# A change to a kernel

A Trainium2 kernel in Tile. Each change is traced through the code before it is run; then its result is given, and at the end why.

## The inputs

From the reference program:

~~~python
D_MODEL = 1024
BATCH = 1
SEQ = 512
DEPTH = 1
N_MEM = 256
GRID_W = 64
EPS = 1e-6
ATT_HEADS = 8
ATT_KV_HEADS = 2
ATT_HEAD_DIM = 64
ATT_Q_DIM = ATT_HEADS * ATT_HEAD_DIM
ATT_KV_DIM = ATT_KV_HEADS * ATT_HEAD_DIM
ATT_BLOCK = 128
ROPE_THETA = 10000.0
ROPE_PAIRS_PER_AXIS = ATT_HEAD_DIM // 4
HG_HEADS = 4
HG_HEAD_K = 128
HG_HEAD_V = 128
HG_KEY_DIM = HG_HEADS * HG_HEAD_K
HG_VAL_DIM = HG_HEADS * HG_HEAD_V
HG_CHUNK = 32
MIX_WIDTH = ATT_Q_DIM + HG_VAL_DIM
IN_SPLITS = (ATT_Q_DIM, ATT_KV_DIM, ATT_KV_DIM, HG_KEY_DIM, HG_KEY_DIM, HG_KEY_DIM, HG_VAL_DIM, HG_VAL_DIM)
N_IN = ATT_Q_DIM + 2 * ATT_KV_DIM + 3 * HG_KEY_DIM + 2 * HG_VAL_DIM
X_HEADS = 4
X_HEAD_DIM = D_MODEL // X_HEADS
D_FF = 2816
CONV_W = 3
kernel_name = "hymba_axial_gqa_hgrn2_sandwich_convffn"
_drawn_inputs = setup_inputs
def setup_inputs(seed: int = 0) -> dict:
    key = jax.random.key(seed)
    ks = jax.random.split(key, 22)
    f32 = jnp.float32
    L = DEPTH
    def nrm(k, shape, scale):
        return jax.random.normal(k, shape, f32) * scale
    def gain(k, shape):
        return 1.0 + nrm(k, shape, 0.05)
    return {
        "x": nrm(ks[0], (BATCH, SEQ, D_MODEL), 1.0),
        "mem": nrm(ks[1], (BATCH, N_MEM, D_MODEL), 1.0),
        "pre_mix_g": gain(ks[2], (L, D_MODEL)),
        "w_in": nrm(ks[3], (L, D_MODEL, N_IN), D_MODEL ** -0.5),
        "q_norm_g": gain(ks[4], (L, ATT_HEAD_DIM)),
        "k_norm_g": gain(ks[5], (L, ATT_HEAD_DIM)),
        "hg_lb": nrm(ks[6], (2, L + 1, HG_KEY_DIM), 0.5),
        "hg_out_norm_g": gain(ks[7], (L, HG_HEAD_V)),
        "w_out": nrm(ks[8], (L, MIX_WIDTH, D_MODEL), MIX_WIDTH ** -0.5),
        "post_mix_g": gain(ks[9], (L, D_MODEL)),
        "pre_x_g": gain(ks[10], (L, D_MODEL)),
        "mem_norm_g": gain(ks[11], (L, D_MODEL)),
        "w_xq": nrm(ks[12], (L, D_MODEL, D_MODEL), D_MODEL ** -0.5),
        "w_xkv": nrm(ks[13], (L, D_MODEL, 2 * D_MODEL), D_MODEL ** -0.5),
        "w_xo": nrm(ks[14], (L, D_MODEL, D_MODEL), D_MODEL ** -0.5),
        "post_x_g": gain(ks[15], (L, D_MODEL)),
        "pre_ffn_g": gain(ks[16], (L, D_MODEL)),
        "w_up": nrm(ks[17], (L, D_MODEL, 2 * D_FF), D_MODEL ** -0.5),
        "conv_w": nrm(ks[18], (L, CONV_W, 2 * D_FF), CONV_W ** -0.5),
        "conv_b": nrm(ks[19], (L, 2 * D_FF), 0.02),
        "w_down": nrm(ks[20], (L, D_FF, D_MODEL), D_FF ** -0.5),
        "post_ffn_g": gain(ks[21], (L, D_MODEL)),
    }
def setup_inputs(seed=0):
    import zlib
    import numpy as np
    out = dict(_drawn_inputs(seed))
    spreads = {}
    factors = {'q_norm_g': 8.0, 'k_norm_g': 8.0, 'conv_b': 4.099, 'hg_lb': 2.879}
    for name, (base, spread) in spreads.items():
        noise = np.random.default_rng([zlib.crc32(name.encode()), seed]).standard_normal(out[name].shape)
        drawn = base * np.exp(spread * noise) if base else spread * noise
        out[name] = jnp.asarray(drawn.astype(out[name].dtype))
    for name, factor in factors.items():
        out[name] = (out[name] * factor).astype(out[name].dtype)
    return out
~~~

## The kernel

This version passes the check below. Parts that the changes do not touch are left out, as marked.

~~~python
from collections import deque
from contextlib import ExitStack
import numpy as np
import concourse.bass as bass
import concourse.tile as tile
from concourse import mybir
F32 = mybir.dt.float32
F32R = mybir.dt.float32r
BF16 = mybir.dt.bfloat16
U8 = mybir.dt.uint8
ACT = mybir.ActivationFunctionType
ALU = mybir.AluOpType
AX = mybir.AxisListType
PSUM = bass.MemoryType.PSUM
P = 128
D = 1024
T = 512
NB = T // P
KC = D // P
M = 256
MB = M // P
FF = 2816
NF = FF // P
EPS = 1e-6
UP_S = (6, 8, 10, 12, 14, 16, 18)
N_MIX, N_WHOLE = 66, 110 - 2 * len(UP_S)
N_DOWN = N_WHOLE + 4 * len(UP_S)
N_UNITS = N_DOWN + 42
NP = NF // 2
GROUPS = ((0, 4), (4, 8), (8, NP))
PRODUCTS = (("w11", "b"), ("t2", "s"), ("t1", "c"), ("w22", "o"), ("t3", "s"), ("t4", "c"), ("w21", "b"))
SUMS = (("t1", "w11", "w12"), ("t3", "w22", "w12"), ("t2", "w22", "t1"), ("t4", "w21", "t2"))
BLOCKS = ("w11", "w12", "w21", "w22")
UP_PRODUCTS = (("w11", 0), ("w22", 1), ("t2", 0), ("w21", 1), ("t3", 1), ("t1", 0), ("t4", 0))
LAY_AHEAD, LOAD_AHEAD = 3, (7, 5)
SIDES_AT = (19, 20)
LOW_FROM = {"diag": 0, "side": 512}
SEEDS_AT = frozenset(range(28, 46)) | frozenset(range(60, 66))
ADDS_AT = frozenset(range(56, 62))
NEG_GROUP = frozenset((p, 1) for p in (2, 5, 6))
AHEAD = 3
HOLD_BLOCK = 4
TURN_STEP, MEM_TURN, UP_TURN = 0, (0, 4), (0, 2)
NEG_SCALAR = frozenset(range(9, 33))
NEG_POOL = frozenset(range(33, 42))
CORE_SHARE, ATT_LEAD = 53.0, 4.0
CORE_WIDE, CORE_END = 8.0, 4.5
KEY_TURNS = {1: (0, 1), 2: (2, 3)}
WARM, SPREAD_STEP = 4, 2
LEVELS = (1, 2, 4, 8, 16, 32, 64)
ASK = 3
MIX_ORDER = (0, 2, 3, 1)
TMP_BUFS = {'ta': 4, 'th': 4, 'tq': 3}
def pat(t, off, dims):
    a = t[:]
    return bass.AP(tensor=a.tensor, offset=a.offset + off, ap=[list(a.ap[0])] + [list(d) for d in dims])
class Act:
    def __init__(self, hi, lo):
        self.hi, self.lo = hi, lo
    def get(self, kc, sl):
        n = next(h for h in self.hi if h is not None).shape[1]
        return self.hi[kc // n][:, kc % n, sl], self.lo[kc // n][:, kc % n, sl]
clock, stuck = [0.0], [False]
def pace(us):
    end = clock[0] + us
    while clock[0] < end and not stuck[0]:
        yield None
def weave(*streams, late=(), until=None):
    live = [[g, 0.0, float(total)] for g, total in streams]
    while live:
        live.sort(key=lambda s: s[1] / s[2])
        for i, s in enumerate(live):
            try:
                step = next(s[0])
            except StopIteration:
                live.remove(s)
                if s[0] is until:
                    return
                break
            if step is None and s[0] in late and i + 1 < len(live):
                s[1] = max(s[1], live[i + 1][1] / live[i + 1][2] * s[2])
            if step is not None:
                s[1] += step
                clock[0] += step
                stuck[0] = False
                break
        else:
            if stuck[0]:
                raise RuntimeError("no stream can go on")
            stuck[0] = True
def layer(tc, io, out):
    nc = tc.nc
    ctx = ExitStack()
    pool = lambda name, **k: ctx.enter_context(tc.tile_pool(name=name, **k))
# ... lines 95 to 98 left out
    wp = pool("wp", bufs=4)
    b8 = pool("b8", bufs=16)
    t4 = pool("t4", bufs=2)
    t2 = pool("t2", bufs=4)
    vp = pool("vp", bufs=1)
    dram = pool("dram", bufs=1, space=bass.MemoryType.DRAM)
    def small():
        return sm.tile([P, 16], F32, name="small", tag="small")
    def bank(tag):
        return ps.tile([P, 512], F32, name="ps_" + tag, tag=tag)
    def big(shape, dt=F32):
        return b8.tile(shape, dt, name="big", tag="big")
    def tmp2(shape=(P, 512), dt=F32, tag="ta"):
        return t2.tile(list(shape), dt, name="tmp2", tag=tag, bufs=TMP_BUFS[tag])
    def tmp4(shape, dt=F32):
        return t4.tile(shape, dt, name="tmp4", tag="tmp4")
    def split(hi, lo, src, eng=None):
        nc.scalar.copy(hi, src)
        (eng or nc.vector).tensor_sub(lo, src, hi.bitcast(F32))
    def split_scaled(hi, lo, src, factor):
        nc.scalar.mul(hi, src, factor)
        nc.vector.scalar_tensor_tensor(out=lo, in0=src, scalar=factor, in1=hi.bitcast(F32), op0=ALU.mult,
                                       op1=ALU.subtract)
    def half(c):
        return slice(c * 512, c * 512 + 512)
    pending, last_pow, last_mm = deque(), [None], [None]
    issued, loaded, taken, last_load, last_low, rooms = [0], [0], [0], [None], [None], [0]
    sums, pair_sums = {}, {}
    def weight_block(name, cols):
        if name in BLOCKS:
            return io["wd"][BLOCKS.index(name)][:, cols]
        return sums[name][cols.start // 1024][:, :cols.stop - cols.start]
    def width(u):
        return slice(u * 1024, min(u * 1024 + 1024, NP * 512))
    plan = [("w", i) for i in range(N_MIX)]
    whole, adds_at = N_MIX, set(ADDS_AT)
    for i in range(NF):
        if i in UP_S:
            plan += [(kind, UP_S.index(i)) for kind in ("diag", "side", "sums", "last")]
        else:
            if i >= 2:
                adds_at.update((len(plan), len(plan) + (i - 1 not in UP_S)))
            plan += [("w", whole), ("w", whole + 1)]
            whole += 2
    assert len(plan) == N_DOWN and whole == N_WHOLE
    spare = [None]
    def raw_room(i):
        if i < N_DOWN:
            rooms[0] += 1
            if rooms[0] % 4 >= 2 and i >= N_MIX + 6:
                return tmp4([P, 1024])
            return rawp.tile([P, 1024], F32, name="raw", tag="raw")
        k = (i - N_DOWN) % 4
        if k < 2:
            return rawp.tile([P, 1024], F32, name="raw", tag="raw")
        if k == 2:
            spare[0] = big([P, 2, 1024])
        return spare[0][:, k - 2, :]
    def source(i):
        kind, n = plan[i]
        return io["w"][n] if kind == "w" else io["wu"][n, ("diag", "side").index(kind)]
    def load_w():
        i = loaded[0]
        loaded[0] += 1
        if i >= N_DOWN:
            p, u = divmod(i - N_DOWN, 6)
            cols = width(u)
            raw = raw_room(i)[:, :cols.stop - cols.start]
            src = weight_block(PRODUCTS[p][0], cols)
        else:
            if plan[i][0] in ("sums", "last"):
                return None
            raw = raw_room(i)
            src = source(i)
        last_load[0] = nc.sync.dma_start(raw, src).ins
        return raw
    def add_blocks(kind, raw, ahead):
        if kind == "diag":
            both = vp.tile([P, 1024], F32, name="both", tag="vv")
            mid = ahead[:, :512]
            with tc.issue_after(last_low[0]):
                nc.vector.tensor_tensor(out=both.rearrange("p (a n) -> p a n", a=2),
                                        in0=raw.rearrange("p (a n) -> p a n", a=2),
                                        in1=mid[:, None, :].to_broadcast([P, 2, 512]), op=ALU.add)
            nc.vector.tensor_add(mid, both[:, :512], raw[:, half(1)])
            pair_sums["sums"] = both
        elif kind == "side":
            pair_sums["last"] = tmp2(tag="tq")
            nc.vector.tensor_add(pair_sums["last"], raw[:, :512], raw[:, half(1)])
    raws = deque()
    def issue():
        i = issued[0]
        issued[0] += 1
        raw = raws.popleft() if raws else load_w()
        kind = plan[i][0] if i < N_DOWN else "w"
        if kind == "diag" and not raws:
            raws.append(load_w())
        if raw is None:
            raw = pair_sums[kind]
        wh = wp.tile([P, 1024], F32R, name="wh", tag="wh")
        wl = wp.tile([P, 1024], F32R, name="wl", tag="wl")
        if raw.shape[1] < 1024:
            wh, wl = wh[:, :raw.shape[1]], wl[:, :raw.shape[1]]
        by_dma = 0 if i in NEG_SCALAR or i in NEG_POOL else LOW_FROM.get(kind, raw.shape[1])
        nc.scalar.copy(wh, raw)
        if by_dma:
            last_low[0] = nc.vector.tensor_sub(wl[:, :by_dma], raw[:, :by_dma], wh[:, :by_dma].bitcast(F32)).ins
        if by_dma < raw.shape[1]:
            if i in NEG_POOL:
                nc.gpsimd.tensor_scalar(wl, wh.bitcast(F32), -1.0, 0.0, op0=ALU.mult, op1=ALU.add)
            else:
                nc.scalar.mul(wl[:, by_dma:], wh[:, by_dma:].bitcast(F32), -1.0)
            nc.gpsimd.dma_start(wl[:, by_dma:], source(i)[:, by_dma:], accum_op=ALU.add)
        add_blocks(kind, raw, raws[0] if raws else None)
        pending.append((wh, wl))
        if i in SEEDS_AT:
            seeds.popleft()()
        if i in adds_at and adds:
            with tc.issue_after(nc.gpsimd.tensor_copy(mark, wl[:, 0:1].bitcast(F32)).ins):
                adds.popleft()()
    seeds, adds = deque(), deque()
    def plan_sums(out_name, first_name, second_name, u):
        n = width(u).stop - width(u).start
        def seed():
            t = dram.tile([P, n + 32], F32, name="sum_%s_%d" % (out_name, u), tag="sum_%s_%d" % (out_name, u))[:, :n]
            sums.setdefault(out_name, []).append(t)
            with tc.issue_after(last_load[0]):
                nc.sync.dma_start(t, weight_block(first_name, width(u)))
        seeds.append(seed)
        adds.append(lambda: nc.gpsimd.dma_start(sums[out_name][u], weight_block(second_name, width(u)),
                                                accum_op=ALU.add))
    for names in SUMS:
        for u in range(6):
            plan_sums(*names, u)
    hold = [N_UNITS]
    def issue_ahead():
        while issued[0] < min(hold[0], taken[0] + AHEAD):
            issue()
        while N_MIX + 4 <= taken[0] and loaded[0] < min(N_UNITS, taken[0] + LOAD_AHEAD[loaded[0] >= N_DOWN]):
            raws.append(load_w())
    def unit(n):
        taken[0] += 1
        issue_ahead()
        wh, wl = pending.popleft()
        return wh.rearrange("p (k n) -> p k n", k=n), wl.rearrange("p (k n) -> p k n", k=n)
    def take():
        taken[0] += 1
        issue_ahead()
        return pending.popleft()
    def mm3(o, a, b, start, stop, again=False):
        nc.tensor.matmul(o, a[0], b[0], start=start, stop=False, skip_group_check=again)
        nc.tensor.matmul(o, a[0], b[1], start=False, stop=False, skip_group_check=again)
        last_mm[0] = nc.tensor.matmul(o, a[1], b[0], start=False, stop=stop, skip_group_check=again).ins
    def blk(b):
        return slice(b * P, (b + 1) * P)
    def rows_bc(src, n):
        return src[None, :].to_broadcast([P, n])
    def gains(*names, eng=None):
        g = big([P, 2, D])
        for i, name in enumerate(names):
            (eng or nc.gpsimd).dma_start(g[:, i, :], rows_bc(io[name], D))
        return [g[:, i, :] for i in range(len(names))]
    def rstd_of(ss, n, width, r=None):
        r = small() if r is None else r
        nc.gpsimd.tensor_scalar(r[:, :n], ss, 1.0 / width, EPS, op0=ALU.mult, op1=ALU.add)
        last_pow[0] = nc.gpsimd.tensor_tensor(out=r[:, :n], in0=r[:, :n], in1=nhalf[:, :n], op=ALU.pow).ins
        return r
    R = 8
    def rstd_part(ss, i, last):
        nc.gpsimd.tensor_scalar(ss[:, i + 4:i + 5], ss[:, i:i + 1], 1.0 / D, ss[:, i + 3:i + 4] if i else EPS,
                                op0=ALU.mult, op1=ALU.add)
        if last:
            last_pow[0] = nc.gpsimd.tensor_tensor(out=ss[:, R:R + 1], in0=ss[:, i + 4:i + 5], in1=nhalf[:, 0:1],
                                                  op=ALU.pow).ins
    def scale_rows(xb, r, g, h, c):
        nc.vector.scalar_tensor_tensor(out=h[:, half(c)], in0=xb[:, half(c)], scalar=r, in1=g[:, half(c)],
                                       op0=ALU.mult, op1=ALU.mult)
    def turn_in(h, act, b, tags):
        for c in range(2):
            o = bank(tags[c]).rearrange("p (k n) -> p k n", k=4)
            for k in range(4):
                nc.tensor.transpose(o[:, k, :], h[:, blk(c * 4 + k)], ident)
            hi, lo = act.hi, act.lo
            if len(hi) == 2:
                split(hi[c][:, :, blk(b)], lo[c][:, :, blk(b)], o)
            else:
                split(hi[0][:, c * 4:c * 4 + 4, blk(b)], lo[0][:, c * 4:c * 4 + 4, blk(b)], o)
    def row_rstd(xb, h):
        ss = small()
        nc.scalar.activation(h, xb, ACT.Square, accum_out=ss[:, 0:1])
        return rstd_of(ss[:, 0:1], 1, D)[:, 0:1]
    def residual_part(ss, y, g, i, cols, last, tag="ta"):
        n = cols.stop - cols.start
        yg = tmp2(tag=tag)[:, :n]
        nc.scalar.activation(yg, y, ACT.Square, accum_out=ss[:, i:i + 1])
        rstd_part(ss, i, last)
        nc.vector.tensor_mul(yg, y, g[:, cols])
        return yg, cols
    def residual_add(ss, part, xb):
        yg, cols = part
        nc.vector.scalar_tensor_tensor(out=xb[:, cols], in0=yg, scalar=ss[:, R:R + 1], in1=xb[:, cols],
                                       op0=ALU.mult, op1=ALU.add)
    def between(x, g_post, g_pre, act):
        def first(b, y):
            ss = small()
            return ss, residual_part(ss, y, g_post, 0, half(0), False, "th")
        def second(b, got, y):
            h = tmp4([P, D])
            ss = small()
            got = got[0], (got[1], residual_part(got[0], y, g_post, 1, half(1), True))
            for c in range(2):
                residual_add(got[0], got[1][c], x[b])
                nc.scalar.activation(h[:, half(c)], x[b][:, half(c)], ACT.Square, accum_out=ss[:, c:c + 1])
                rstd_part(ss, c, c == 1)
            for c in range(2):
                scale_rows(x[b], ss[:, R:R + 1], g_pre, h, c)
            return lambda: turn_in(h, act, b, y_tags[0][b] + y_tags[1][b])
        return first, second
    def new_act():
        return Act([big([P, 4, T], F32R) for _ in range(2)], [big([P, 4, T], F32R) for _ in range(2)])
    def room_x():
        xt = [big([P, 2, D]) for _ in range(2)]
        return [xt[b // 2][:, b % 2, :] for b in range(NB)]
    def load_x():
        x = room_x()
        for b in range(NB):
            nc.sync.dma_start(x[b], io["x"][blk(b), :])
        return x
    MM = 0.216
    def proj_fm(act, n, tag, use):
        o = bank(tag)
        w = unit(8)
        for kc in range(8):
            mm3(o[:, :n], (w[0][:, kc, :], w[1][:, kc, :]), act.get(kc, slice(0, n)), kc == 0, kc == 7)
            if kc % 2 and kc < 7:
                yield 6 * MM * n / 512
        use(o)
        yield 6 * MM * n / 512
    def proj_tm(act, tags, use, n=512):
        o = [bank(t) for t in tags]
        nk = 1024 // n
        for j in range(8 // nk):
            w = unit(nk)
            for b in range(len(tags)):
                for k in range(nk):
                    kc = nk * j + k
                    mm3(o[b][:, :n], act.get(kc, blk(b)), (w[0][:, k, :], w[1][:, k, :]), kc == 0, kc == 7)
                if kc == 7:
                    use(b, o[b])
                yield 3 * nk * MM * n / 512
    y_tags = ("b", "b", "c", "c"), ("s", "s", "o", "o")
    def res_step(o, act, b, j, w, first, last):
        for k in range(2):
            mm3(o, act.get(2 * j + k, blk(b)), (w[0][:, k, :], w[1][:, k, :]), first and k == 0, last and k == 1)
    def res_first(act, order, ready):
        y0 = [bank(t) for t in y_tags[0]]
        for i, j in enumerate(order):
            while not ready(j):
                yield None
            w = unit(2)
            for b in range(NB):
                res_step(y0[b], act, b, j, w, i == 0, i == 3)
                yield 6 * MM
        return y0
    def res_second(act, order, y0, done):
        y1 = [bank(t) for t in y_tags[1]]
        hold[0] = taken[0] + 4
        ws = [unit(2) for _ in range(4)]
        got = [done[0](b, y0[b]) for b in range(NB)]
        turns = deque()
        for b in range(NB + 1):
            for i, j in enumerate(order):
                if b < NB:
                    res_step(y1[b], act, b, j, ws[i], i == 0, i == 3)
                if 1 < b < NB and i == TURN_STEP:
                    turns.popleft()()
            if b:
                turns.append(done[1](b - 1, got[b - 1], y1[b - 1]))
            if b == HOLD_BLOCK:
                hold[0] = N_UNITS
                issue_ahead()
        return turns
    def drain(g):
        for _ in g:
            pass
    ident = const.tile([P, P], F32, name="ident")
    gcol = const.tile([P, KC], F32, name="gcol")
    parity = const.tile([P, P + 2], F32R, name="parity")
    nhalf = const.tile([P, 16], F32, name="nhalf")
    mark = const.tile([P, 1], F32, name="mark")
# ... lines 389 to 396 left out
    def load_xt(kc, n):
        nc.sync.dma_start(xt[kc // 4][:, kc % 4:kc % 4 + n, :], io["xt"][:, kc:kc + n, :])
    raw = rawp.tile([P, 1024], F32, name="raw", tag="raw")
# ... lines 400 to 402 left out
    loaded[0] = 1
# ... lines 404 to 409 left out
    for _ in range(WARM):
        nc.tensor.matmul(warm_ps[:, :256], ones, warm[:, :256], start=True, stop=True)
    hT = new_act()
    after = []
    def split_x(kc):
        src = xt[kc // 4][:, kc % 4, :]
        hi, lo = hT.get(kc, slice(0, T))
        cast = nc.scalar.mul(hi, src, gcol[:, kc:kc + 1]).ins
        rest = nc.vector.scalar_tensor_tensor(out=lo, in0=src, scalar=gcol[:, kc:kc + 1], in1=hi.bitcast(F32),
                                              op0=ALU.mult, op1=ALU.subtract).ins
        return cast, rest
    def split_w(wh, wl, raw):
        cast = (nc.scalar.copy if after else nc.vector.tensor_copy)(wh, raw).ins
        return cast, nc.vector.tensor_sub(wl, raw, wh.bitcast(F32)).ins
    def in_turn(make, *args):
        with ExitStack() as stack:
            for ins in after:
                stack.enter_context(tc.issue_after(ins))
            after[:] = make(*args)
# ... lines 429 to 431 left out
    for j in range(4):
        if j >= 2:
            w_raw.append(load_w())
        wh = wp.tile([P, 1024], F32R, name="wh", tag="wh")
        wl = wp.tile([P, 1024], F32R, name="wl", tag="wl")
# ... lines 437 to 449 left out
    ident_r = const.tile([P, P], F32R, name="ident_r")
# ... lines 451 to 454 left out
    hold[0] = 6
    issue_ahead()
    rx = const.tile([P, 2 * NB], F32, name="rx")
    for b in range(NB):
        nc.scalar.activation(tmp4([P, D]), xr[b], ACT.Square, accum_out=rx[:, b:b + 1])
# ... lines 460 to 464 left out
    def spread_r():
        r_ps = bank("c")
        with tc.issue_after(last_mm[0]):
            for b in range(NB):
                nc.tensor.matmul(r_ps[:, blk(b)], ones, diag_r[:, b, :], start=True, stop=True)
        copied = nc.scalar.copy(r_bc, r_ps).ins
        hold[0] = N_UNITS
        with tc.issue_after(copied):
            issue_ahead()
        for b in range(NB):
            put_v(b, v_ps[b])
    masks = const.tile([P, len(LEVELS), P], U8, name="masks")
    masks_f = tmp4([P, len(LEVELS), P])
    lbt = const.tile([P, 2, 2, 4], F32, name="lbt")
    og = const.tile([P, 1], F32, name="og")
    cw = const.tile([P, 2 * NF, 4], F32, name="cw")
    qkg = const.tile([P, 2, 64], F32, name="qkg")
# ... lines 482 to 489 left out
    lb = const.tile([P, 2, 4], F32, name="lb")
    oml = const.tile([P, 2, 4], F32, name="oml")
    lmx = const.tile([P, 2, 4], F32, name="lmx")
# ... lines 493 to 500 left out
    mix = Act([None] * 4, [None] * 4)
    def pair(act, i):
        t = big([P, 2, 2, T], F32R)
        act.hi[i], act.lo[i] = t[:, 0], t[:, 1]
    begun = [0]
    sg_box, heads, qkv, rec_done, last_gate = [], {}, {}, [0], [None]
    def put_v(b, o):
        nc.scalar.mul(v[:, b, :], o, r[:, b:b + 1])
    def scaled(put):
        def use(o):
            z = tmp2()
            nc.vector.tensor_mul(z, o, r_bc)
            put(z)
        return use
    def put_sg(b, o):
        if not sg_box:
            sg_box.append(big([P, NB, T]))
        s = tmp2()
        nc.scalar.activation(s, o, ACT.Sigmoid, scale=r[:, b:b + 1])
        nc.vector.scalar_tensor_tensor(out=sg_box[0][:, b, :], in0=o, scalar=r[:, b:b + 1], in1=s,
                                       op0=ALU.mult, op1=ALU.mult)
        sg_box.append(b)
    def hgrn_in(h, between=()):
        qk = big([P, 2, 2, T])
        tt = big([P, 2048])
        q = tmp2(tag="tq")
        def put_q(z):
            nc.scalar.activation(q, z, ACT.Sigmoid)
            nc.vector.tensor_mul(q, z, q)
        def put_f(d):
            def put(z):
                f = tt[:, d * T:(d + 1) * T]
                k = qk[:, 1, d, :]
                nc.scalar.activation(f, z, ACT.Sigmoid)
                nc.scalar.activation(k, z, ACT.Sigmoid, scale=-1.0)
                last_gate[0] = nc.scalar.activation(f, f, ACT.Identity, scale=oml[:, d, h:h + 1],
                                                    bias=lb[:, d, h:h + 1]).ins
                nc.vector.scalar_tensor_tensor(out=qk[:, 0, 1 - d, :], in0=f, scalar=oml[:, d, h:h + 1], in1=q,
                                               op0=ALU.mult, op1=ALU.mult)
            return put
# ... lines 541 to 547 left out
        while h not in heads:
# ... lines 549 to 555 left out
        diag = a[:, :, 0, :]
# ... lines 557 to 641 left out
        ss = small()
# ... lines 643 to 678 left out
        ss = small()
# ... lines 680 to 692 left out
    def put_kv(b, z):
        vv = qkv["vv"]
        split_scaled(vv[:, b, :, 0, :], vv[:, b, :, 1, :], z[:, 128:256].rearrange("p (h d) -> p h d", h=2), r[:, b:b + 1])
        kr = norm_rope(z[:, 0:128], 2, 1, b)
        if "kd" not in qkv:
            qkv["kd"] = big([P, NB, 2, 2, 2, 64], F32R)
        kd = qkv["kd"][:, b]
        (nc.vector.tensor_copy if b == NB - 1 else nc.scalar.copy)(
            kd[:, :, 0], kr[:, :, None, :].to_broadcast([P, 2, 2, 64]))
        nc.vector.tensor_tensor(out=kd[:, :, 1], in0=kr[:, :, None, :].to_broadcast([P, 2, 2, 64]),
                                in1=kd[:, :, 0].bitcast(F32), op=ALU.subtract)
    def turn_k(b):
        o = bank(tm_tags[b]).rearrange("p (k n) -> p k n", k=4)
        kd4 = qkv["kd"][:, b].rearrange("p a b c d -> p (a b) (c d)")
        for i in range(4):
            nc.tensor.transpose(o[:, i, :].bitcast(F32R), kd4[:, i, :], ident_r)
        nc.scalar.copy(qkv["kT"][:, :, blk(b)], o)
    def load_tables():
        qkv["tables"] = big([P, 6, NB, 64])
        nc.scalar.dma_start(qkv["tables"][:, 4:6], io["rope"])
    def open_qkv():
        qkv["rope"] = rope_tables()
        qkv["kT"] = big([P, 4, T], F32R)
        qkv["vv"] = vp.tile([P, NB, 2, 2, 64], F32R, name="vv", tag="vv")
        qkv["qT"] = [big([P, 4, T], F32R) for _ in range(2)]
    def rope_q(b, z):
        qr = norm_rope(z, 8, 0, b)
        qs = tmp4([P, 8, 2, 64], F32R)
        split(qs[:, :, 0, :], qs[:, :, 1, :], qr)
        return qs.rearrange("p h a d -> p h (a d)")
    def turn_q(b, q3):
        for g in range(2):
            o = bank("c").rearrange("p (k n) -> p k n", k=4)
            for i in range(4):
                nc.tensor.transpose(o[:, i, :].bitcast(F32R), q3[:, 4 * g + i, :], ident_r)
            if g:
                nc.vector.tensor_copy(qkv["qT"][g][:, :, blk(b)], o)
            else:
                nc.scalar.copy(qkv["qT"][g][:, :, blk(b)], o)
    tm_tags = ("s", "s", "o", "o")
    kv = {}
    def mem_load():
        kv["g"], = gains("mem_norm_g", eng=nc.scalar)
        kv["rows"] = big([P, MB, D])
        for b in range(MB):
            nc.scalar.dma_start(kv["rows"][:, b, :], io["mem"][blk(b), :])
    def mem_norm():
        for b in range(MB):
            m = kv["rows"][:, b, :]
            r = row_rstd(m, tmp4([P, D]))
            for c in range(2):
                scale_rows(m, r, kv["g"], m, c)
    def mem_turn(b):
        if b == 0:
            kv["m"] = Act([big([P, 8, M], F32R)], [big([P, 8, M], F32R)])
        turn_in(kv["rows"][:, b, :], kv["m"], b, "so")
# ... lines 749 to 759 left out
        def rope_job(b):
            return lambda: roped.__setitem__(b, rope_q(b, zs[b]))
        def turn_job(b):
            return lambda: turn_q(b, roped[b])
# ... lines 764 to 770 left out
    def all_cores():
        for h in range(4):
            yield from hgrn_core(h)
    for i, _ in enumerate(hgrn_in(0)):
# ... lines 775 to 798 left out
        def scores(i):
            h, qb = divmod(i, 4)
            s = bank("s")
            for c in range(2):
                nc.tensor.matmul(s, qT[h // 4][:, h % 4, blk(qb)], kT[:, 2 * (h // 4) + c, :],
                                 start=c == 0, stop=c == 1)
            probs[i] = softmax(s, 1, 512)
        def turn(i):
            if i % 4 == 0:
                pts[i // 4] = [big([P, 4, T], F32R) for _ in range(2)]
            (hi, lo), e = pts[i // 4], probs.pop(i)
            o = bank("o").rearrange("p (k n) -> p k n", k=4)
            for c in range(4):
                nc.tensor.transpose(o[:, c, :], e[:, 0, blk(c)], ident)
            split(hi[:, :, blk(i % 4)], lo[:, :, blk(i % 4)], o)
        def weigh(h):
            pt = pts.pop(h)
            if h % 2 == 0:
                atts[h // 2] = tmp2()
            att = atts[h // 2]
            o = bank("o")
            for c in range(4):
                for j in range(2):
                    nc.tensor.matmul(o, vv[:, c, h // 4].rearrange("p a d -> p (a d)"), pt[j][:, c, :],
                                     start=c + j == 0, stop=c == 3 and j == 1)
            low, high = slice(0, 64), slice(64, 128)
            dst, oth = (low, high) if h % 2 == 0 else (high, low)
            nc.scalar.copy(att[dst, :], o[oth, :])
            nc.vector.tensor_add(att[dst, :], o[dst, :], att[dst, :])
            if h % 2:
                if h % 4 == 1:
                    pair(mix, h // 4)
                split(*mix.get(h // 2, slice(0, T)), att)
                att_done[0] += 1
# ... lines 833 to 844 left out
    def put_kx(c):
        def put(o):
            split(*kv["k"].get(c, slice(0, M)), o[:, :M])
        return put
    def put_vx(c):
        t = big([P, 2, MB, T], F32R)
        kv["v", c] = Act([t[:, 0]], [t[:, 1]])
        def put(b, o):
            split(*kv["v", c].get(b, slice(0, T)), o)
        return put
    def attention_filler():
        kv["k"] = Act([None] * 2, [None] * 2)
        for c in range(8):
# ... lines 858 to 860 left out
            for step in proj_fm(kv["m"], M, "b", put_kx(c)):
                yield step
                turned[0] = c > max(KEY_TURNS)
            for b in KEY_TURNS.get(c, ()):
                turn_k(b)
        yield from proj_tm(kv["m"], "bb", put_vx(0))
        while rec_done[0] < 4:
            yield None
        kv["y0"] = yield from res_first(mix, MIX_ORDER, lambda j: rec_done[0] == 4 if j >= 2 else att_done[0] >= 2 * j + 2)
    weave((cores, 34.0), (attention(), 46.0), (attention_filler(), 52.0))
    x = load_x()
    g_post, g_pre = gains("post_mix_g", "pre_x_g")
    hT = new_act()
    turns = res_second(mix, MIX_ORDER, kv["y0"], between(x, g_post, g_pre, hT))
    for n, _ in enumerate(proj_tm(kv["m"], "ss", put_vx(1))):
        if n in MEM_TURN:
            turns.popleft()()
    kx = kv["k"]
    qx, ox = Act([None] * 4, [None] * 4), Act([None] * 4, [None] * 4)
    asked, heads_done = [0], [0]
    def put_qx(c):
        def put(o):
            hi, lo = qx.get(c, slice(0, T))
            nc.scalar.mul(hi, o, 0.0625)
            nc.vector.scalar_tensor_tensor(out=lo, in0=o, scalar=0.0625, in1=hi.bitcast(F32),
                                           op0=ALU.mult, op1=ALU.subtract)
        return put
    def queries():
        for c in range(8):
            if c % 2 == 0:
                pair(qx, c // 2)
            yield from proj_fm(hT, T, "b", put_qx(c))
            asked[0] = c + 1
        kv["x0"] = yield from res_first(ox, range(4), lambda j: heads_done[0] > j)
    def cross():
        probs, pts = {}, {}
        def scores(i):
            h, g = divmod(i, 2)
            s = bank("s")
            for j in range(2):
                for c in range(2):
                    mm3(s[:, j * 256:j * 256 + 256], qx.get(2 * h + c, blk(2 * g + j)),
                        kx.get(2 * h + c, slice(0, M)), c == 0, c == 1)
            probs[i] = softmax(s, 2, 256)
        def turn(i):
            h, g = divmod(i, 2)
            if g == 0:
                pts[h] = big([P, 2, MB, T], F32R)
            pt, e = pts[h], probs.pop(i)
            o = bank("o").rearrange("p (k n) -> p k n", k=2)
            for c in range(MB):
                for j in range(2):
                    nc.tensor.transpose(o[:, c, blk(j)], e[:, j, blk(c)], ident)
            cs = slice(g * 256, g * 256 + 256)
            split(pt[:, 0, :, cs], pt[:, 1, :, cs], o)
        def weigh(h):
            pt = pts.pop(h)
            pair(ox, h)
            for c in range(2):
                o = bank("o")
                for i in range(MB):
                    mm3(o, kv["v", h // 2].get(i, blk(2 * (h % 2) + c)), (pt[:, 0, i, :], pt[:, 1, i, :]), i == 0, i == MB - 1)
                split(*ox.get(2 * h + c, slice(0, T)), o)
            heads_done[0] += 1
        n = 8
        for i in range(n + 4):
            while i < n and asked[0] < min(8, 2 * (i // 2) + ASK):
                yield None
            if i < n:
                scores(i)
            if 2 <= i <= n + 1:
                turn(i - 2)
            if i >= 4 and i % 2 == 0:
                weigh((i - 4) // 2)
            yield 2.2
    weave((queries(), 58.0), (cross(), 34.0))
    g_post, g_pre = gains("post_x_g", "pre_ffn_g")
    hT = new_act()
    turns = res_second(ox, range(4), kv["x0"], between(x, g_post, g_pre, hT))
    acts, sides, gates, last_act = [], [], {}, [None]
    half_t = [slice(0, 256), slice(256, 512)]
    def group_sides(g):
        n = GROUPS[g][1] - GROUPS[g][0]
        even, odd = acts[g]
        t = big([P, 2, 4, 256])
        sides.append(t)
        nc.vector.tensor_sub(t[:, 0, :n], even[:, :n, half_t[1]], odd[:, :n, half_t[1]])
        nc.vector.tensor_sub(t[:, 1, :n], even[:, :n, half_t[0]], t[:, 0, :n])
        nc.vector.tensor_sub(even[:, :n, half_t[1]], even[:, :n, half_t[1]], even[:, :n, half_t[0]])
    def left_side(p, g):
        n = GROUPS[g][1] - GROUPS[g][0]
        even, odd = acts[g]
        if p == 3:
            nc.vector.tensor_sub(sides[g][:, 1, :n], odd[:, :n, half_t[0]], sides[g][:, 1, :n])
        if 1 <= p <= 3:
            src = sides[g][:, p % 2, :n]
# ... lines 957 to 959 left out
        hi, lo = t[:, 0, :n], t[:, 1, :n]
# ... lines 961 to 969 left out
    def lay_ahead(i):
        while len(laid) < min(len(order), i):
            laid[order[len(laid)]] = left_side(*order[len(laid)])
    def conv(c, i, u):
# ... lines 974 to 983 left out
        else:
            if i % 8 == 0:
                acts.append([big([P, 4, T]) for _ in range(2)])
                if i == 16:
                    for c2 in range(2):
                        nc.gpsimd.dma_start(acts[2][c2][:, 3, :], rows_bc(io["post_ffn_g"][half(c2)], 512))
            nc.vector.tensor_mul(acts[-1][i % 2][:, i // 2 % 4, :], gates.pop(i), a)
            if i in SIDES_AT:
                group_sides(SIDES_AT.index(i))
            if i == 20:
                lay_ahead(1)
    up_tags = "bsco"
    first = [(c, i) for i in range(2) for c in range(2)]
    ws = [unit(8) for _ in first]
    us = [bank(up_tags[n]) for n in range(4)]
    for part in range(2):
        cols = slice(part * 256, part * 256 + 256)
        for n in range(4):
            for kc in range(8):
                mm3(us[n][:, cols], (ws[n][0][:, kc, :], ws[n][1][:, kc, :]), hT.get(kc, cols), kc == 0, kc == 7)
            if part:
                conv(*first[n], us[n])
            elif n in UP_TURN:
                turns.popleft()()
    fulls = [big([P, 4, T]) for _ in range(2)]
    wide = [big([P, 2, 4, 256]) for _ in range(2)]
    s1, s2, s3, s4 = wide[0][:, 0], wide[0][:, 1], wide[1][:, 0], wide[1][:, 1]
    (a11, a21), (a12, a22) = [[f[:, :, t] for t in half_t] for f in fulls]
    sums_of_h = [(t[:, 0], t[:, 1]) for t in (big([P, 2, 4, 256], F32R) for _ in range(4))]
    of_h = [(s1, a21, a22), (s2, a11, s1), (s3, a21, a11), (s4, a12, s2)]
    def full_h(k):
        nc.vector.tensor_add(fulls[k], hT.hi[k].bitcast(F32), hT.lo[k].bitcast(F32))
    def sum_of_h(k):
        o, i0, i1 = of_h[k]
        nc.vector.tensor_sub(o, i0, i1)
        split(*sums_of_h[k], o)
# ... lines 1020 to 1025 left out
    def next_bank():
        tag_at[0] += 1
        return bank(up_tags[(tag_at[0] - 1) % 4])
# ... lines 1029 to 1073 left out
    assert not seeds and not adds
    def out_part(ss, y, i, cols, last, tag="ta"):
        n = cols.stop - cols.start
        yg = tmp2(tag=tag)[:, :n]
        nc.scalar.activation(yg, y, ACT.Square, accum_out=ss[:, i:i + 1])
        rstd_part(ss, i, last)
        g0 = cols.start % 512
        nc.vector.tensor_mul(yg, y, acts[2][cols.start // 512][:, 3, g0:g0 + n])
        return yg, cols
    lay_ahead(3)
    group_sides(2)
    def products(y, p, j, w, b):
        hi, lo = laid[p, j // 4]
        ac, wc = (slice(None), j % 4, blk(b)), half(j % 2)
        mm3(y[b], (hi[ac], lo[ac]), (w[0][:, wc], w[1][:, wc]), j == 0 and p < 6, j == NP - 1, p == 6)
    def finish(b, ss, done):
        for i, part in enumerate(done):
            residual_add(ss, part, x[b])
            (nc.sync, nc.scalar)[i % 2].dma_start(out[blk(b), part[1]], x[b][:, part[1]])
# ... lines 1093 to 1095 left out
    for p, (_, tag) in enumerate(PRODUCTS):
# ... lines 1097 to 1142 left out
    def tm(w, c0, order=range(4)):
        w3 = w[:, c0:c0 + 512].reshape(KC, P, 512)
        for j in order:
            units.append(w3[2 * j:2 * j + 2].transpose(1, 0, 2).reshape(P, 1024))
    def fm(w, c0):
        units.append(w[:, c0:c0 + P].reshape(KC, P, P).transpose(1, 0, 2).reshape(P, 1024))
    def head(h):
        for base in (768, 1280, 1792):
            fm(w_in, base + h * P)
# ... lines 1152 to 1158 left out
    kv = w_in[:, 512:768].reshape(KC, P, 256)
# ... lines 1160 to 1177 left out
def pack_up(w_up):
    w = w_up.reshape(2, 4, P, 2, NF, P).transpose(4, 0, 3, 2, 1, 5)
    w = w.reshape(NF, 4, P, 512)[list(UP_S)]
    return w[:, [0, 3, 1, 2]].reshape(len(UP_S), 2, 2, P, 512).transpose(0, 1, 3, 2, 4).reshape(len(UP_S), 2, P, 1024)
def pack_down(w_down):
    w = w_down.reshape(NP, 2, P, 2, 512).transpose(1, 3, 2, 0, 4)
    return w.reshape(4, P, NP * 512)
def shape_constants():
    t = np.arange(T)
    inv = np.power(np.float32(10000.0), -np.arange(16, dtype=np.float32) / np.float32(16))
    ang = np.concatenate([(t // 64)[:, None].astype(np.float32) * inv,
                          (t % 64)[:, None].astype(np.float32) * inv], axis=-1)
    cos, sin = np.cos(ang), np.sin(ang)
    cc = np.repeat(cos, 2, axis=1)
    ss = np.stack([-sin, sin], axis=-1).reshape(T, 64)
    rope = np.stack([cc, ss]).reshape(2, NB, P, 64).transpose(2, 0, 1, 3)
    p = np.arange(P)
    masks = np.stack([((p[:, None] // m) ^ (p[None, :] // m)) == 1 for m in LEVELS], axis=1)
    return {"rope": rope.astype(np.float32), "masks": masks.astype(np.float32), "ident": np.eye(P, dtype=np.float32)}
def kernel(**inputs):
# ... lines 1198 to 1215 left out
    io, feed = {}, {}
    for name, arr in arrays.items():
        arr = np.ascontiguousarray(arr)
        feed[f"in_{name}_dram"] = arr
        io[name] = nc.dram_tensor(f"in_{name}_dram", arr.shape, mybir.dt.from_np(arr.dtype), kind="ExternalInput").ap()
    out = nc.dram_tensor("out_0_dram", (T, D), F32, kind="ExternalOutput").ap()
# ... lines 1222 to 1226 left out
~~~

## The check

Each version is built for the chip and then run in the instruction-level simulator with its race detector on. The run must end, and the outputs must be finite and agree with the reference within bounds. A version can fail by a data race, a semaphore race, a deadlock, NaN or inf, wrong values, a read of memory that it has not written, or a refusal by the build. The simulator fills memory that was never written with NaN and refuses most reads of bytes that still belong to an earlier tile. Tile gives a tile its slot at its first write; tiles of one tag take their slots in the order in which the code first writes them, while other ready work may be reordered; a deadlock over slots is found when the kernel is built.

## Change 1, to the kernel above

~~~diff
--- before.py
+++ after.py
@@ -23,8 +23,9 @@
 NF = FF // P
 EPS = 1e-6
 UP_S = (6, 8, 10, 12, 14, 16, 18)
-N_MIX, N_WHOLE = 66, 110 - 2 * len(UP_S)
-N_DOWN = N_WHOLE + 4 * len(UP_S)
+N_PLAIN, N_MIX, N_WHOLE = 58, 66, 110 - 2 * len(UP_S)
+N_UP = N_PLAIN + 14
+N_DOWN = N_UP + N_WHOLE - N_MIX + 4 * len(UP_S)
 N_UNITS = N_DOWN + 42
 NP = NF // 2
 GROUPS = ((0, 4), (4, 8), (8, NP))
@@ -35,12 +36,14 @@
 LAY_AHEAD, LOAD_AHEAD = 3, (7, 5)
 SIDES_AT = (19, 20)
 LOW_FROM = {"diag": 0, "side": 512}
-SEEDS_AT = frozenset(range(28, 46)) | frozenset(range(60, 66))
-ADDS_AT = frozenset(range(56, 62))
+SEEDS_AT = frozenset(range(28, 46)) | frozenset(range(58, 72))
+ADDS_AT = frozenset(range(42, 50)) | frozenset(range(56, 62))
+XO_AT = {"w11": 58, "w21": 60, "w12": 62, "w22": 64}
+XO_UNITS = ("w11", "w11", "t3", "t3", "keep", "keep", "t4", "t2", "t4", "t2", "t1", "t1", "w22", "w22")
 NEG_GROUP = frozenset((p, 1) for p in (2, 5, 6))
 AHEAD = 3
 HOLD_BLOCK = 4
-TURN_STEP, MEM_TURN, UP_TURN = 0, (0, 4), (0, 2)
+TURN_STEP, MEM_TURN, UP_TURN = 0, (0, 4), (1, 2)
 NEG_SCALAR = frozenset(range(9, 33))
 NEG_POOL = frozenset(range(33, 42))
 CORE_SHARE, ATT_LEAD = 53.0, 4.0
@@ -123,14 +126,20 @@
         return slice(c * 512, c * 512 + 512)
     pending, last_pow, last_mm = deque(), [None], [None]
     issued, loaded, taken, last_load, last_low, rooms = [0], [0], [0], [None], [None], [0]
-    sums, pair_sums = {}, {}
+    sums, pair_sums, cross_sums = {}, {}, {}
     def weight_block(name, cols):
         if name in BLOCKS:
             return io["wd"][BLOCKS.index(name)][:, cols]
         return sums[name][cols.start // 1024][:, :cols.stop - cols.start]
     def width(u):
         return slice(u * 1024, min(u * 1024 + 1024, NP * 512))
-    plan = [("w", i) for i in range(N_MIX)]
+    plan = [("w", i) for i in range(N_PLAIN)]
+    for i, name in enumerate(XO_UNITS):
+        u = XO_UNITS[:i].count(name)
+        if name == "keep":
+            plan.append(("keep", XO_AT["w21"] + u))
+        else:
+            plan.append(("w", XO_AT[name] + u) if name in XO_AT else ("xs", (name, u)))
     whole, adds_at = N_MIX, set(ADDS_AT)
     for i in range(NF):
         if i in UP_S:
@@ -145,7 +154,7 @@
     def raw_room(i):
         if i < N_DOWN:
             rooms[0] += 1
-            if rooms[0] % 4 >= 2 and i >= N_MIX + 6:
+            if rooms[0] % 4 >= 2 and i >= N_UP + 6:
                 return tmp4([P, 1024])
             return rawp.tile([P, 1024], F32, name="raw", tag="raw")
         k = (i - N_DOWN) % 4
@@ -156,7 +165,9 @@
         return spare[0][:, k - 2, :]
     def source(i):
         kind, n = plan[i]
-        return io["w"][n] if kind == "w" else io["wu"][n, ("diag", "side").index(kind)]
+        if kind == "xs":
+            return cross_sums[n]
+        return io["w"][n] if kind in ("w", "keep") else io["wu"][n, ("diag", "side").index(kind)]
     def load_w():
         i = loaded[0]
         loaded[0] += 1
@@ -195,8 +206,12 @@
             raws.append(load_w())
         if raw is None:
             raw = pair_sums[kind]
-        wh = wp.tile([P, 1024], F32R, name="wh", tag="wh")
-        wl = wp.tile([P, 1024], F32R, name="wl", tag="wl")
+        if kind == "keep":
+            kept = big([P, 2, 1024], F32R)
+            wh, wl = kept[:, 0], kept[:, 1]
+        else:
+            wh = wp.tile([P, 1024], F32R, name="wh", tag="wh")
+            wl = wp.tile([P, 1024], F32R, name="wl", tag="wl")
         if raw.shape[1] < 1024:
             wh, wl = wh[:, :raw.shape[1]], wl[:, :raw.shape[1]]
         by_dma = 0 if i in NEG_SCALAR or i in NEG_POOL else LOW_FROM.get(kind, raw.shape[1])
@@ -227,6 +242,20 @@
         seeds.append(seed)
         adds.append(lambda: nc.gpsimd.dma_start(sums[out_name][u], weight_block(second_name, width(u)),
                                                 accum_op=ALU.add))
+    def cross_block(name, u):
+        return io["w"][XO_AT[name] + u] if name in XO_AT else cross_sums[name, u]
+    def plan_cross_sums(out_name, first_name, second_name, u):
+        def seed():
+            t = dram.tile([P, 1024 + 32], F32, name="xsum_%s_%d" % (out_name, u), tag="xsum_%s_%d" % (out_name, u))
+            cross_sums[out_name, u] = t[:, :1024]
+            with tc.issue_after(last_load[0]):
+                nc.sync.dma_start(cross_sums[out_name, u], cross_block(first_name, u))
+        seeds.append(seed)
+        adds.append(lambda: nc.gpsimd.dma_start(cross_sums[out_name, u], cross_block(second_name, u),
+                                                accum_op=ALU.add))
+    for names in SUMS:
+        for u in range(2):
+            plan_cross_sums(*names, u)
     for names in SUMS:
         for u in range(6):
             plan_sums(*names, u)
@@ -234,7 +263,7 @@
     def issue_ahead():
         while issued[0] < min(hold[0], taken[0] + AHEAD):
             issue()
-        while N_MIX + 4 <= taken[0] and loaded[0] < min(N_UNITS, taken[0] + LOAD_AHEAD[loaded[0] >= N_DOWN]):
+        while N_UP + 4 <= taken[0] and loaded[0] < min(N_UNITS, taken[0] + LOAD_AHEAD[loaded[0] >= N_DOWN]):
             raws.append(load_w())
     def unit(n):
         taken[0] += 1
@@ -298,21 +327,21 @@
         yg, cols = part
         nc.vector.scalar_tensor_tensor(out=xb[:, cols], in0=yg, scalar=ss[:, R:R + 1], in1=xb[:, cols],
                                        op0=ALU.mult, op1=ALU.add)
-    def between(x, g_post, g_pre, act):
-        def first(b, y):
+    def between(x, g_post, g_pre, act, tags=None):
+        def first(b, y, c=0):
             ss = small()
-            return ss, residual_part(ss, y, g_post, 0, half(0), False, "th")
-        def second(b, got, y):
+            return ss, residual_part(ss, y, g_post, 0, half(c), False, "th")
+        def second(b, got, y, c=1):
             h = tmp4([P, D])
             ss = small()
-            got = got[0], (got[1], residual_part(got[0], y, g_post, 1, half(1), True))
+            got = got[0], (got[1], residual_part(got[0], y, g_post, 1, half(c), True))
             for c in range(2):
                 residual_add(got[0], got[1][c], x[b])
                 nc.scalar.activation(h[:, half(c)], x[b][:, half(c)], ACT.Square, accum_out=ss[:, c:c + 1])
                 rstd_part(ss, c, c == 1)
             for c in range(2):
                 scale_rows(x[b], ss[:, R:R + 1], g_pre, h, c)
-            return lambda: turn_in(h, act, b, y_tags[0][b] + y_tags[1][b])
+            return lambda: turn_in(h, act, b, tags[b] if tags else y_tags[0][b] + y_tags[1][b])
         return first, second
     def new_act():
         return Act([big([P, 4, T], F32R) for _ in range(2)], [big([P, 4, T], F32R) for _ in range(2)])
@@ -876,8 +905,40 @@
         if n in MEM_TURN:
             turns.popleft()()
     kx = kv["k"]
-    qx, ox = Act([None] * 4, [None] * 4), Act([None] * 4, [None] * 4)
-    asked, heads_done = [0], [0]
+    qx = Act([None] * 4, [None] * 4)
+    asked, heads_done, left, f32 = [0], [0], {}, {}
+    halves = [slice(0, 256), slice(256, 512)]
+    def new_left(name):
+        t = big([P, 2, 4, 256], F32R)
+        left[name] = t[:, 0], t[:, 1]
+    def cross_product(o, name, i, w, start, stop, again=False):
+        hi, lo = left[name]
+        for b in range(2):
+            for k in range(2):
+                ac = slice(None), 2 * i + k, blk(b)
+                mm3(o[b], (hi[ac], lo[ac]), (w[0][:, k, :], w[1][:, k, :]), start and k == 0, stop and k == 1,
+                    again)
+            yield 6 * MM
+    def cross_output():
+        near_y = [bank("c") for _ in range(2)]
+        kept = big([P, 4, 512])
+        for i in range(2):
+            while heads_done[0] <= i:
+                yield None
+            yield from cross_product(near_y, "a11", i, unit(2), i == 0, i == 1)
+        for b in range(2):
+            nc.scalar.copy(kept[:, b], near_y[b])
+        for i in range(2):
+            yield from cross_product(near_y, "d", i, unit(2), False, i == 1, True)
+        for b in range(2):
+            nc.scalar.copy(kept[:, 2 + b], near_y[b])
+        last_w = [unit(2) for _ in range(2)]
+        while heads_done[0] <= 2:
+            yield None
+        far_y = [bank("s") for _ in range(2)]
+        yield from cross_product(near_y, "a22", 0, unit(2), False, False, True)
+        yield from cross_product(far_y, "r2", 0, unit(2), True, False)
+        kv["x0"] = near_y, far_y, kept, last_w
     def put_qx(c):
         def put(o):
             hi, lo = qx.get(c, slice(0, T))
@@ -891,7 +952,7 @@
                 pair(qx, c // 2)
             yield from proj_fm(hT, T, "b", put_qx(c))
             asked[0] = c + 1
-        kv["x0"] = yield from res_first(ox, range(4), lambda j: heads_done[0] > j)
+        yield from cross_output()
     def cross():
         probs, pts = {}, {}
         def scores(i):
@@ -915,12 +976,42 @@
             split(pt[:, 0, :, cs], pt[:, 1, :, cs], o)
         def weigh(h):
             pt = pts.pop(h)
-            pair(ox, h)
+            n = h % 2
+            both = slice(2 * n, 2 * n + 2)
+            if h == 0:
+                new_left("a11")
+                f32["d"], f32["a21"] = [tmp4([P, 4, 256]) for _ in range(2)]
+            elif h == 2:
+                his, los = [big([P, 2, 4, 256], F32R) for _ in range(2)]
+                left["a12"], left["a22"] = [(his[:, t], los[:, t]) for t in range(2)]
+                f32["both"] = his, los
+                for name in ("r2", "s1", "r4"):
+                    new_left(name)
+            d, a21 = f32["d"], f32["a21"]
+            if h >= 2:
+                r4 = tmp2((P, 2, 256), tag="th")
             for c in range(2):
-                o = bank("o")
+                o, at = bank("o"), 2 * n + c
                 for i in range(MB):
-                    mm3(o, kv["v", h // 2].get(i, blk(2 * (h % 2) + c)), (pt[:, 0, i, :], pt[:, 1, i, :]), i == 0, i == MB - 1)
-                split(*ox.get(2 * h + c, slice(0, T)), o)
+                    mm3(o, kv["v", h // 2].get(i, blk(2 * n + c)), (pt[:, 0, i, :], pt[:, 1, i, :]), i == 0, i == MB - 1)
+                o_near, o_far = [o[:, t] for t in halves]
+                if h < 2:
+                    nc.scalar.copy(a21[:, at], o_far)
+                    split(left["a11"][0][:, at], left["a11"][1][:, at], o_near)
+                    nc.vector.tensor_sub(d[:, at], o_near, a21[:, at])
+                else:
+                    his, los = f32["both"]
+                    split(his[:, :, at], los[:, :, at], o.rearrange("p (a t) -> p a t", a=2))
+                    nc.vector.tensor_add(d[:, at], d[:, at], o_far)
+                    nc.vector.tensor_sub(r4[:, c], o_near, d[:, at])
+                    nc.vector.tensor_sub(a21[:, at], a21[:, at], o_far)
+            if h == 1:
+                new_left("d")
+                split(*left["d"], d)
+            elif h >= 2:
+                for name, src in (("r2", d[:, both]), ("s1", a21[:, both]), ("r4", r4)):
+                    hi, lo = left[name]
+                    split(hi[:, both], lo[:, both], src)
             heads_done[0] += 1
         n = 8
         for i in range(n + 4):
@@ -936,7 +1027,44 @@
     weave((queries(), 58.0), (cross(), 34.0))
     g_post, g_pre = gains("post_x_g", "pre_ffn_g")
     hT = new_act()
-    turns = res_second(ox, range(4), kv["x0"], between(x, g_post, g_pre, hT))
+    first_part, second_part = between(x, g_post, g_pre, hT, ("bs", "co", "co", "co"))
+    near_y, far_y, kept, last_w = kv["x0"]
+    got, turns = {}, deque()
+    drain(cross_product(near_y, "a22", 1, unit(2), False, True, True))
+    c21 = [tmp2(tag="tq") for _ in range(2)]
+    for b in range(2):
+        nc.scalar.copy(c21[b], near_y[b])
+    drain(cross_product(far_y, "r2", 1, unit(2), False, True))
+    for b in range(2):
+        nc.vector.tensor_sub(c21[b], c21[b], far_y[b])
+        got[2 + b] = first_part(2 + b, c21[b])
+    for i in range(2):
+        drain(cross_product(far_y, "s1", i, unit(2), False, i == 1, True))
+    for b in range(2):
+        c22 = tmp2(tag="tq")
+        nc.vector.tensor_sub(c22, far_y[b], kept[:, 2 + b])
+        turns.append(second_part(2 + b, got[2 + b], c22))
+    for i in range(2):
+        drain(cross_product(far_y, "r4", i, unit(2), False, i == 1, True))
+    hold[0] = taken[0] + 4
+    for b in range(2):
+        c12 = tmp2(tag="tq")
+        nc.vector.tensor_sub(c12, far_y[b], kept[:, b])
+        got[b] = first_part(b, c12, 1)
+    last_y = [bank("b") for _ in range(2)]
+    hi, lo = left["a12"]
+    for b in range(2):
+        for i in range(2):
+            for k in range(2):
+                ac = slice(None), 2 * i + k, blk(b)
+                mm3(last_y[b], (hi[ac], lo[ac]), (last_w[i][0][:, k, :], last_w[i][1][:, k, :]),
+                    i + k == 0, i + k == 2)
+        turns.popleft()()
+        c11 = tmp2(tag="tq")
+        nc.vector.tensor_add(c11, last_y[b], kept[:, b])
+        turns.append(second_part(b, got[b], c11, 0))
+    hold[0] = N_UNITS
+    issue_ahead()
     acts, sides, gates, last_act = [], [], {}, [None]
     half_t = [slice(0, 256), slice(256, 512)]
     def group_sides(g):
@@ -997,7 +1125,7 @@
     ws = [unit(8) for _ in first]
     us = [bank(up_tags[n]) for n in range(4)]
     for part in range(2):
-        cols = slice(part * 256, part * 256 + 256)
+        cols = half_t[1 - part]
         for n in range(4):
             for kc in range(8):
                 mm3(us[n][:, cols], (ws[n][0][:, kc, :], ws[n][1][:, kc, :]), hT.get(kc, cols), kc == 0, kc == 7)
~~~

### Trace

1. Hunks in order.
 - Constants: `N_PLAIN = 58`, `N_UP = 72`, new `N_DOWN`; `SEEDS_AT`, `ADDS_AT`, `XO_AT`, `XO_UNITS`, `UP_TURN = (1, 2)`.
 - `plan`: 14 units replace plan slots 58..65; kinds "keep" and "xs".
 - `raw_room`, `issue_ahead`: thresholds move to `N_UP`. `source` reads `cross_sums`.
 - `issue`: "keep" writes a `big` tile instead of `wp`.
 - `plan_cross_sums`: eight DRAM tiles, seeds and adds.
 - `between`: column-half argument and turn tags.
 - `cross_output`, `weigh`: left operands in `big`, `tmp4`, "th"; banks "c" and "s".
 - `res_second(ox, ...)` replaced by seven products in open code; tags "tq", "b".
 - Up projection: second token half first.

2. Counts. `N_DOWN` = 72 + 30 + 28 = 130; plan length is 58 + 14 + 30 whole + 28 block entries = 130, and `whole` runs 66 to 96, so the assert holds. Seeds: 8 + 24 = 32; `SEEDS_AT` has 18 + 14 = 32. Adds: 32; fixed 8 + 6 = 14, plus dynamic 7 (i = 7, 9, .., 19, one each) + 12 (i = 2, 3, 4, 5, 20, 21, two each) = 19, total 33, guarded by `and adds`. `assert not seeds and not adds` is met.

3. Is each sum seeded before its add and added before its load? Cross seeds fall at 28..35 and adds at 42..49, order t1, t3, t2, t4, so t2's add of t1 and t4's add of t2 come later. The first "xs" unit is 60. For the down weights, t1 is seeded at 36..41 and added at 56..61; t3 is seeded at 42..45, 58, 59 and first added at unit 76; t2 at 60..65, t4 at 66..71. `cross_sums[n]` is filled by `seed` under the key `(name, u)`, which `plan` carries. The DRAM tiles are Tile tiles, so seed, accumulate and load are ordered by tracked dependencies.

4. Are the signs right when sums only add? t1 = w11+w12, t3 = w22+w12, t2 = w22+w11+w12, t4 = t2+w21. In `weigh`: d = a11−a21; from heads 2 and 3, d gains a22, giving r2 = a11−a21+a22; r4 = a12−r2; s1 = a21−a22. Products:
 - `near_y` = a11·w11, kept in 0..1; adding d·t3 gives kept 2..3; adding a22·t4 follows.
 - `far_y` = r2·t2, then + s1·t1, then + r4·w22.
 - c21 = near − far. The w12 terms: (a11−a21)+a22−(a11−a21+a22) = 0. w21: a22. w22: a11−a21+a22−r2 = 0. w11: a11+a22−r2 = a21. Correct.
 - c22 = r2·t2+s1·t1−a11·w11−d·t3: w11: r2+s1−a11 = 0; w12: r2+s1−d = a21; w22: r2−d = a22. Correct.
 - c12: w11: r2+s1−a11 = 0; w12: r2+s1 = a11; w22: r2+r4 = a12. Correct.
 - c11 = a12·w21 + a11·w11. Correct. The split of `d` into `left["d"]` happens at h == 1, before a22 is added.

5. Does the unit order match? Taken: w11 ×2, t3 ×2, `last_w` (keep, 60 and 61 of the arrays = w21), then t4, t2 inside the weave, t4, t2, t1 ×2, w22 ×2. `XO_UNITS` lists exactly that. `XO_AT` presumes w_xo lies at 58..65 with column half 0 first; `tm` gives four row pairs per half. The call in pack_weights is left out, though the removed code took eight units after the queries in that form.

6. Are operands present before use? a11 i = 0 waits `heads_done` ≥ 1, i = 1 and d wait for 2, a22/r2 i = 0 wait for 3 and read chunks 0, 1, which head 2 wrote. The second halves follow the weave. Loops by hand: at asked = 7, cross runs i = 4, 5; after asked = 8 it runs i = 6..10 in a burst, so all waits end.

7. PSUM accumulation. `near_y` starts once per bank, in "c"; d and a22 come with `start` false and `again` true. The Trainium skill's PSUM page says bits persist and matmuls without the first flag add where they are set, and that the hardware allows a synchronised mid-group read; the `kept` copies here follow products that end with `stop` true, with Tile ordering the next matmul after them. No other start lands in that bank while it is held. `far_y` starts at r2 i = 0. The up projection mirrors the two column halves; the second start clears bits only, after the first half's group is complete.

8. Banks and turns. `far_y` takes "s" after the last `scores` in code order. Turns for blocks 2, 3 use "co": "c" is free after the c21 copies. Turn 0 uses "bs", turn 1 "co" at n = 1, 2, beside one up bank per tag. If each tag has two banks, as eight banks and four tags suggest, they fit; the pool line is left out. Part 0 reads tokens 256..511, turned by 2 and 3; part 1 reads blocks 0, 1 after both pops. Closed by `cols = half_t[1 - part]`.

9. Slots of `big` (16, 8 KiB each). At weigh(2): x 2, vx 2, seven left tiles, pts 2, perhaps kx 2 = 15, with hT already drained by the eighth query product. Later x 2 + left 7 + kept 1 + keep 2 + gains 1 = 13. At turn 2 a11, d, r2, s1, r4 are finished: x 2, gains 1, his, los, kept, keep 2 = 8, plus hT 4 = 12. No squeeze.

10. `tmp4` has two slots: d and a21 hold both from weigh(0) to weigh(3). Would anything between need one? `raw_room` uses it only from unit 78. softmax is left out, so its tag is not seen. After weigh(3): h2, h3, h0, h1, then raws 78 and 79 (78 % 4 = 2). These loads are written in code at taken = 76, before turns 0 and 1 free their slots, but the turns do not depend on unit 78, and the scheduler lets ready work pass; the slot order h0, h1, 78, 79 is acyclic.

11. `wp` has four slots: keep units bypass it, so units 68..71 drain in order while 72..74 follow. "tq" three slots: c21 ×2, c22 takes the third, then reuses c21's, read already by `first_part`. "th": r4 ×2, then four first parts, each r4 dead by then. No cycle.

12. Operand rules: each new VectorE two-input op has at most one PSUM operand (`o_near` with `a21`, `far_y` with `kept`); GpSimd touches no PSUM. `second` uses `half(c)` before the inner `for c` rebinds c. Column halves pair with the right gain via `cols`.

13. Weighed: no step ended in a fault. The riskiest new access is the pair of long-lived `tmp4` tiles d and a21; among printed lines, `i >= N_UP + 6` keeps weight loads out of that pool until both are split. What remains is softmax's unseen tag and the position of w_xo. Forecast: the version is expected to pass.

Verdict before the run: it passes the check (chance of passing: 80 in 100).

### Result

The version passed the check.

## Why change 1 passed

A near version was refused by the build:

~~~text
AssertionError: tensor_tensor: in0 and in1 cannot both be in PSUM; an instruction reads at most one non-scalar input from PSUM (copy one to SBUF first)
  line 1349, in kernel: layer(tc, io, out)
  line 1037, in layer: nc.vector.tensor_sub(c21, near_y[b], far_y[b])
~~~

From that version to this one:

~~~diff
--- before.py
+++ after.py
@@ -1032,9 +1032,11 @@
     got, turns = {}, deque()
     drain(cross_product(near_y, "a22", 1, unit(2), False, True, True))
+    c21 = [tmp2(tag="tq") for _ in range(2)]
+    for b in range(2):
+        nc.scalar.copy(c21[b], near_y[b])
     drain(cross_product(far_y, "r2", 1, unit(2), False, True))
     for b in range(2):
-        c21 = tmp2(tag="tq")
-        nc.vector.tensor_sub(c21, near_y[b], far_y[b])
-        got[2 + b] = first_part(2 + b, c21)
+        nc.vector.tensor_sub(c21[b], c21[b], far_y[b])
+        got[2 + b] = first_part(2 + b, c21[b])
     for i in range(2):
         drain(cross_product(far_y, "s1", i, unit(2), False, i == 1, True))
~~~

The place that could break most easily is the c21 block. `near_y` (banks "c") and `far_y` (banks "s") are both PSUM tiles, and c21 is their difference. This version first runs `nc.scalar.copy(c21[b], near_y[b])` into an SBUF "tq" tile, then `nc.vector.tensor_sub(c21[b], c21[b], far_y[b])`, so only `far_y[b]` comes from PSUM.

The near version wrote `nc.vector.tensor_sub(c21, near_y[b], far_y[b])`. The build's message quotes that line and says "in0 and in1 cannot both be in PSUM". The rule comes from the message. The Trainium skill's PSUM page states the same limit and adds that trn2 reads the second such input as zeros with no error. The near version's effect on a chip was not run.

The other combinations keep one SBUF side through `kept`, filled by ScalarE copies in `cross_output`: `far_y[b]` with `kept[:, 2 + b]`, `far_y[b]` with `kept[:, b]`, and `last_y[b]` with `kept[:, b]`. In `weigh`, `o_near` meets `a21` or `d`, and `o_far` meets `d` or `a21`, all SBUF.

The values hold as well. Near minus far leaves a21·w11 + a22·w21, because the w12 and w22 terms cancel.

The trace in hindsight. Step 12 decided it: each new VectorE op has at most one PSUM input. It did not name the c21 subtraction, where the near version failed, and step 13 put the riskiest access in `tmp4` instead.

Step 1 is false in "seven products in open code". The a11 and d products and the first halves of a22 and r2 run in `cross_output`; the open code holds the second halves of a22 and r2, and s1, r4 and a12.

Step 9's "x 2, vx 2, seven left tiles, pts 2, perhaps kx 2 = 15" counts high. By code order the keys are last read in `scores(7)` and the first value tile in `weigh(1)`, which leaves 12. `kept` and the two "keep" weight tiles are rightly absent: in the burst of step 6, `weigh(2)` and `weigh(3)` are written before `cross_output` takes its second unit.

Steps 5, 8 and 10 rested on left-out lines: the w_xo packing, the PSUM pool and softmax. The pass settles these for the simulator only.

To carry over. When a change combines matrix products still in PSUM by VectorE add or subtract, check every two-input instruction for a second non-scalar input in PSUM and find the copy that moves one side to SBUF.
